# A change to a kernel

A Trainium2 kernel in raw Bass. Each change is traced through the code before it is run; then its result is given, and at the end why.

## The inputs

From the reference program:

~~~python
D_MODEL = 1024
BATCH = 1
SEQ = 512
DEPTH = 1
CHUNK = 64
N_MEM = 256
EPS = 1e-6
A_HEADS = 16
A_KV_HEADS = 2
A_HEAD_DIM = 64
A_GROUP = A_HEADS // A_KV_HEADS
WINDOW = 128
WIN_CHUNKS = WINDOW // CHUNK
KEY_SPAN = WIN_CHUNKS * CHUNK
REL_BUCKETS = 32
REL_MAX_DIST = WINDOW
X_HEADS = 4
X_HEAD_DIM = 128
POOL_WINDOWS = (2, 4, 8, 16)
POOL_GROUPS = len(POOL_WINDOWS)
POOL_GROUP_DIM = 128
POOL_WIDTH = POOL_GROUPS * POOL_GROUP_DIM
N_BRANCH = 3
D_FF = -(-8 * D_MODEL // 768) * 256
A_Q = A_HEADS * A_HEAD_DIM
A_KV = A_KV_HEADS * A_HEAD_DIM
X_Q = X_HEADS * X_HEAD_DIM
IN_COLS = A_Q + 2 * A_KV + X_Q + POOL_WIDTH + N_BRANCH * D_MODEL
kernel_name = "hybrid_swa_sink_pool_memxattn_block"
_drawn_inputs = setup_inputs
def setup_inputs(seed: int = 0) -> dict:
    key = jax.random.key(seed)
    ks = jax.random.split(key, 24)
    f32 = jnp.float32
    def nrm(k, shape, fan_in):
        return jax.random.normal(k, shape, f32) * (fan_in ** -0.5)
    def gain(k, shape):
        return jnp.ones(shape, f32) + 0.02 * jax.random.normal(k, shape, f32)
    L = DEPTH
    return {
        "x": jax.random.normal(ks[0], (BATCH, SEQ, D_MODEL), f32),
        "mem": jax.random.normal(ks[1], (BATCH, N_MEM, D_MODEL), f32),
        "norm_mix_pre": gain(ks[2], (L, D_MODEL)),
        "norm_mix_post": gain(ks[3], (L, D_MODEL)),
        "norm_mem": gain(ks[4], (L, D_MODEL)),
        "w_in": nrm(ks[5], (L, D_MODEL, IN_COLS), D_MODEL),
        "rel_bias": 0.1 * jax.random.normal(ks[6], (REL_BUCKETS, A_HEADS), f32),
        "attn_sinks": 0.5 * jax.random.normal(ks[7], (L, A_HEADS), f32),
        "w_mem_kv": nrm(ks[8], (L, D_MODEL, 2 * X_Q), D_MODEL),
        "w_pool_map": nrm(ks[9], (L, POOL_GROUPS, POOL_GROUP_DIM, POOL_GROUP_DIM), POOL_GROUP_DIM),
        "pool_scale": gain(ks[10], (L, POOL_WIDTH)),
        "w_branch_a": nrm(ks[11], (L, A_Q, D_MODEL), A_Q),
        "w_branch_x": nrm(ks[12], (L, X_Q, D_MODEL), X_Q),
        "w_branch_p": nrm(ks[13], (L, POOL_WIDTH, D_MODEL), POOL_WIDTH),
        "w_out": nrm(ks[14], (L, D_MODEL, D_MODEL), D_MODEL),
        "norm_ffn_pre": gain(ks[15], (L, D_MODEL)),
        "norm_ffn_post": gain(ks[16], (L, D_MODEL)),
        "w_ffn_gate": nrm(ks[17], (L, D_MODEL, D_FF), D_MODEL),
        "w_ffn_up": nrm(ks[18], (L, D_MODEL, D_FF), D_MODEL),
        "w_ffn_down": nrm(ks[19], (L, D_FF, D_MODEL), D_FF),
    }
def setup_inputs(seed=0):
    import zlib
    import numpy as np
    out = dict(_drawn_inputs(seed))
    spreads = {}
    factors = {'norm_mix_pre': 3.073,
     'norm_mix_post': 3.653,
     'norm_mem': 8.0,
     'rel_bias': 14.997,
     'attn_sinks': 64.0,
     'pool_scale': 9.841,
     'norm_ffn_pre': 3.447,
     'norm_ffn_post': 51.976}
    for name, (base, spread) in spreads.items():
        noise = np.random.default_rng([zlib.crc32(name.encode()), seed]).standard_normal(out[name].shape)
        drawn = base * np.exp(spread * noise) if base else spread * noise
        out[name] = __import__('jax').numpy.asarray(drawn.astype(out[name].dtype))
    for name, factor in factors.items():
        out[name] = (out[name] * factor).astype(out[name].dtype)
    return out
~~~

## The kernel

This version passes the check below. Parts that the changes do not touch are left out, as marked.

~~~python
import math
from contextlib import ExitStack
import numpy as np
import concourse.bass as bass
from concourse import mybir
F32 = mybir.dt.float32
F32R = mybir.dt.float32r
BF16 = mybir.dt.bfloat16
ALU = mybir.AluOpType
ACT = mybir.ActivationFunctionType
AX_X = mybir.AxisListType.X
P = 128
SEQ, D, N_MEM = 512, 1024, 256
TT, MT, KT = SEQ // P, N_MEM // P, D // P
CHUNK = 64
NC_ = SEQ // CHUNK
A_HEADS, HD, GROUPS = 16, 64, 2
KEYS = 2 * CHUNK
X_HEADS = 4
# ... lines 20 to 30 left out
PIN_COL = QX_COL + X_HEADS * P
GATE_COL = PIN_COL + 4 * P
A_UNITS = GROUPS * NC_ // 2
X_UNITS = X_HEADS
# ... lines 35 to 51 left out
    large = exact + (np.log(np.maximum(n, 1) / exact) / np.log(KEYS / exact) * (nb - exact)).astype(np.int32)
    ids = (rel > 0) * nb + np.where(n < exact, n, np.minimum(large, nb - 1))
    cuts = [0] + [i for i in range(1, len(ids)) if ids[i] != ids[i - 1]] + [len(ids)]
    return [(a, b, int(ids[a])) for a, b in zip(cuts, cuts[1:])]
def products():
# ... lines 57 to 63 stand in the diff
    steps += [[("pin", g)] for g in range(4)]
    def gates(jp):
        return [[("gate", 6 * jp + 2 * b + i)] for b in range(3) for i in range(2)]
    def merge(jp):
        a = [[("a", 2 * jp)], [("a", 2 * jp + 1)]]
        return a + [[("p", j), ("x", j)] for j in (2 * jp, 2 * jp + 1)]
    steps += gates(0) + gates(1)
    steps += merge(0) + gates(2) + merge(1) + gates(3) + merge(2) + merge(3)
    steps[MEM_SUM].append(("mem_sum", 0))
    steps[MEM_SUM + 2].append(("mem_scale", 0))
    first = steps.index([("pin", 0)])
    for g in range(4):
        steps[first + 3 + 2 * g].append(("map", g))
    n = len(steps)
    stream = [("step", s) for s in range(n)]
    for c, at in ((1, n - 2), (0, n - 6)):
        stream[at:at] = [("out", 2 * c), ("out", 2 * c + 1)]
    stream += [("out", k) for k in range(4, KT)]
    stream += [("ffn", e) for e in range(4)]
    stream += [("down", k) for k in range(FT)]
    return steps, stream
def encoder_block(nc, x, mem_t, g_mix_pre, g_mix_post, g_mem, w_in, rel_bias, sinks, w_mem_kv, w_pool_map,
                  pool_scale, w_branch_a, w_branch_x, w_branch_p, w_out, g_ffn_pre, g_ffn_post,
                  w_gate, w_up, w_down, out):
    steps, stream = plan()
    NS = len(steps)
    tiles = [t for s in steps for t in s]
    tile_no = {t: n for n, t in enumerate(tiles)}
    step_end = np.cumsum([len(s) for s in steps]).tolist()
    at_stream = {g: n for n, g in enumerate(stream)}
    UNIT0 = steps.index([("q", 5)])
    copied_kinds = ("mem", "k", "v", "q", "qx", "pin", "gate")
    copied_no, merged_no = {}, {}
    for t in tiles:
        d = copied_no if t[0] in copied_kinds else merged_no
        d[t] = len(d) + 1
    def ap(t, offset, pattern):
        return bass.AP(t.tensor, t.offset + offset, pattern)
    def row_bcast(v, n=D):
        return ap(v, 0, [[0, P], [1, n]])
    BASE = 16512
    def sb(name, kb, shape, dt=F32):
# ... lines 106 to 113 stand in the diff
    k_dup = sb("k_dup", 96, [P, GROUPS, CHUNK + SEQ])
    v_c = sb("v_c", 100.5, [P, NC_, P])
    raw_early = sb("raw_early", 104.5, [P, 2, 1024])
    bias = sb("bias", 104.5, [P, GROUPS, 4, KEYS])
    mv = sb("mv", 108.5, [P, MT, X_HEADS, P])
# ... lines 119 to 121 left out
    mrg_hi, mrg_lo = sb("mrg_hi", 96, [P, KT, SEQ], F32R), sb("mrg_lo", 112, [P, KT, SEQ], F32R)
    oa_hi, oa_lo = sb("oa_hi", 128, [P, 8, SEQ], F32R), sb("oa_lo", 144, [P, 8, SEQ], F32R)
    x_in = sb("x_in", 128, [P, TT, D])
    memT_in = sb("memT_in", 144, [P, KT, N_MEM])
    square0 = sb("square0", 152, [P, D])
    mem_sq = sb("mem_sq", 160, [P, KT, N_MEM])
    diag = sb("diag", 168, [P, MT, P])
# ... lines 129 to 135 stand in the diff
    qx = sb("qx", 192, [P, X_HEADS, SEQ])
    mk = sb("mk", 200, [P, X_HEADS, N_MEM])
    mixed = [sb(f"mixed{i}", 192 + 2 * i, [P, SEQ]) for i in range(2)]
    part = sb("part", 200, [P, SEQ])
    out_at = [40, 48, 56, 64, 72, 80, 88, 196]
    wo_hi = [sb(f"wo_hi{k}", a, [P, D], F32R) for k, a in enumerate(out_at)]
    wo_lo = [sb(f"wo_lo{k}", a + 4, [P, D], F32R) for k, a in enumerate(out_at)]
    x1 = sb("x1", 128, [P, TT, D])
    g_post_b = sb("g_post_b", 144, [P, D])
    h2 = {}
    for i, b in enumerate(("B11", "B21", "B12", "B22")):
        h2[b] = [sb(f"{b}_{part}", 148 + 8 * i + 4 * m, [P, 4, 2 * P], F32R) for m, part in enumerate(("hi", "lo"))]
    for i, b in enumerate(("T1", "T2", "T3", "T4")):
        h2[b] = [sb(f"{b}_{part}", 40 + 8 * i + 4 * m, [P, 4, 2 * P], F32R) for m, part in enumerate(("hi", "lo"))]
    y = [sb(f"y{i}", 180 + 4 * i, [P, D]) for i in range(2)]
    g_ffn_pre_b = sb("g_ffn_pre_b", 188, [P, D])
    f = sb("f", 84, [P, FT, SEQ])
    plain = {b: sb(f"{b}_f32", 112 + 4 * i, [P, 4, 2 * P]) for i, b in enumerate(("B11", "B21", "B12", "B22"))}
    plain |= {b: sb(f"{b}_f32", 96 + 4 * i, [P, 4, 2 * P]) for i, b in enumerate(("T1", "T2", "T3", "T4"))}
    sums = [sb("sum_odd", 180, [P, 4, 2 * P]), sb("sum_even", 184, [P, 4, 2 * P])]
    op_at = [72, 76, 80, 16, 20, 24, 28]
    op_slot = [[sb(f"op{i}_{part}", a, [P, 4, 2 * P], F32R) for a, part in zip(at, ("hi", "lo"))]
               for i, at in enumerate(((72, 76), (80, 192), (16, 20), (24, 28)))]
    up_out, gate_out = sb("up_out", 32, [P, 2, SEQ]), sb("gate_out", 36, [P, 2, SEQ])
    kept = {u: sb(u, 196 + 2 * n, [P, 2, 2 * P]) for n, u in enumerate(("U1", "U2", "U3"))}
    y_post = [sb(f"y_post{i}", 32 + 4 * i, [P, D]) for i in range(2)]
    down_at = [180, 188, 148, 156, 48, 40, 56, 64, 172]
    ND = len(down_at)
    wd_hi = [sb(f"wd_hi{k}", a, [P, D], F32R) for k, a in enumerate(down_at)]
# ... lines 165 to 171 left out
    ident = sb("ident", 206, [P, P])
# ... lines 173 to 186 left out
    rstd = small("rstd", [P, 20])
# ... lines 188 to 195 left out
    NORM_X, NORM_MIX, NORM_POST, NORM_MEM = 0, TT, 3 * TT, 4 * TT
    norm_parts = [1] * NORM_MIX + [2, 1] * TT + [2] * TT
    norm_part = [sum(norm_parts[:n]) for n in range(len(norm_parts))]
    with ExitStack() as ctx:
        pair = [ctx.enter_context(nc.psum_tensor(f"pair{i}", [P, 2, SEQ], F32)) for i in range(4)]
        def bk(i):
            return pair[i // 2][:, i % 2, :]
        def row_bank(t, h):
            return bk(2 * PAIR_OF[t] + h)
# ... lines 205 to 207 left out
        for n, t in enumerate(tiles):
            step = next(i for i, end in enumerate(step_end) if n < end)
            free = 3 if UNIT0 - 2 <= step <= UNIT0 + 2 * UNITS + 1 else 4
            last = {b: m for m, b in enumerate(bank_of)}
            b = min(range(free), key=lambda i: last.get(i, -1))
            bank_of.append(b)
            bank_before[n] = last.get(b)
        last_in_o_bank = max(n for n, b in enumerate(bank_of) if b == O_BANK and n < step_end[UNIT0])
        first_in_o_bank = min(n for n, b in enumerate(bank_of) if b == O_BANK and n >= step_end[UNIT0])
# ... lines 217 to 223 stand in the diff
        gain_loaded = {n: sem(f"gain_{n}") for n in ("mem", "pre", "post", "ffn_pre", "ffn_post")}
        rel_loaded, rel_built, rel_saved, bias_loaded = (sem(n) for n in ("rel_loaded", "rel_built", "rel_saved", "bias_loaded"))
        smalls_loaded = sem("smalls_loaded")
        consts_ready, pads_ready, warmed = sem("consts_ready"), sem("pads_ready"), sem("warmed")
        ones_ready = sem("ones_ready")
        pool_chain, vec_chain = sem("pool_chain"), sem("vec_chain")
        weights_hi, weights_split = sem("weights_hi"), sem("weights_split")
        half_in, half_hi, half_split = sem("half_in"), sem("half_hi"), sem("half_split")
        mem_hi_done, mem_split = sem("mem_hi_done"), sem("mem_split")
        mem_squared, mem_summed, mem_rstd_ready, diag_ready = (sem(n) for n in ("mem_squared", "mem_summed", "mem_rstd_ready", "diag_ready"))
        squares_summed, rstd_ready = sem("squares_summed"), sem("rstd_ready")
        rows_normed, rows_turned, turned_hi, turned_split = (sem(n) for n in ("rows_normed", "rows_turned", "turned_hi", "turned_split"))
# ... lines 236 to 241 stand in the diff
        out_full, rows_gained, x1_ready = sem("out_full"), sem("rows_gained"), sem("x1_ready")
        ffn_full, silu_ready, f_ready, f_hi_done, f_split = (sem(n) for n in ("ffn_full", "silu_ready", "f_ready", "f_hi_done", "f_split"))
        plain_ready, t_hi_done, t_split = sem("plain_ready"), sem("t_hi_done"), sem("t_split")
        block_in = {b: sem(f"{b}_in") for b in ("A11", "A12", "A21", "A22")}
        sums_ready = sem("sums_ready")
        ops_hi, ops_split, product_done = sem("ops_hi"), sem("ops_split"), sem("product_done")
        kept_ready, blocks_out, silu_done = sem("kept_ready"), sem("blocks_out"), sem("silu_done")
        down_used, down_full, result_ready, stored = (sem(n) for n in ("down_used", "down_full", "result_ready", "stored"))
# ... lines 250 to 254 left out
        def chunk_halves(first):
# ... lines 256 to 261 left out
            else:
                t, i = steps[n][0]
                if t == "p":
                    return [v[:, :, P * i:P * i + 2 * P] for v in (wp_v, wx_v)]
                if t == "mem":
# ... lines 267 to 269 left out
                elif t == "gate":
                    v, col = w_in_v, GATE_COL + D * (i % 6 // 2) + 2 * P * (i // 6)
# ... lines 272 to 276 left out
        def raw_view(s):
            r = raw_of(s // 2)
            if stream[s][0] in ("out", "down"):
                return r[:, s % 2, :]
            return r[:, :, :].rearrange("p a (k c) -> p (a k) c", c=2 * P)[:, :, P * (s % 2):P * (s % 2) + P]
        def split_at(s):
            kind, n = stream[s]
            if kind == "step":
                return w_hi[n % 3][:, :, :], w_lo[n % 3][:, :, :]
            if kind == "ffn":
                return w_hi[n % 4][:, :, :], w_lo[n % 4][:, :, :]
            if kind == "out":
                return wo_hi[n][:, :], wo_lo[n][:, :]
            return wd_hi[n % ND][:, :], wd_lo[n % ND][:, :]
# ... lines 291 to 297 stand in the diff
                eng.wait_ge(tile_full, len(tiles))
                eng.wait_ge(mrg_split, KT)
            elif kind == "ffn" and n < 3:
                eng.wait_ge(tile_full, len(tiles))
            elif kind == "ffn" and n == 3:
                eng.wait_ge(out_full, TT)
            elif kind == "down" and n < 2:
                if n == 0:
                    eng.wait_ge(ops_split, OPS * PAIRS)
                else:
                    eng.wait_ge(product_done, OPS * (PAIRS - 1) + 6)
            elif kind == "down" and n < ND:
                eng.wait_ge(product_done, OPS * (PAIRS - 1) + n - 1)
# ... lines 311 to 317 stand in the diff
            elif s % 2 == 0:
                eng.wait_ge(raw_in[s // 2 % 2], raw_count(s // 2))
            wait_split_free(eng, s)
            eng.activation(split_at(s)[0], raw_view(s), ACT.Copy).then_inc(weights_hi, 1)
        def split_lo(eng, s):
            eng.wait_ge(weights_hi, s + 1)
            hi, lo = split_at(s)
            eng.tensor_tensor(lo, raw_view(s), hi.bitcast(F32), ALU.subtract).then_inc(weights_split, 1)
        def stream_upto(step):
            return at_stream[("step", min(step + 2, NS - 1))] + 1
# ... lines 328 to 331 left out
        def unit_at(step, phase):
            u, r = divmod(step - UNIT0, 2)
            return u if r == phase and 0 <= u < UNITS else None
        def o_at(u, hi):
            kind, a, b = unit_of(u)
            if kind == "a":
                at = 2 * CHUNK * b
                v = (oa_hi if hi else oa_lo)[:, 4 * a:4 * a + 4, at:at + 2 * CHUNK]
                return v.rearrange("p j (c t) -> p c j t", c=2)
            return (ox_hi if hi else ox_lo)[:, a, :]
        def o_psum(u):
            v = bk(O_BANK)
            return v.rearrange("p (c j t) -> p c j t", c=2, j=4) if u < A_UNITS else v
        def turned_at(e, hi):
            return (hT_hi if hi else hT_lo)[:, e, :]
# ... lines 347 to 353 stand in the diff
            return raw[i][:, :, :].rearrange("p a (k c) -> p (a k) c", c=2 * P)
        def block_of(name):
            if name[0] == "S":
                return sums[(int(name[1]) + 1) % 2][:, :, :]
            k = 4 * (int(name[2]) - 1)
# ... lines 359 to 367 left out
        def h2_at(t, h, hi):
            return h2[f"B{h + 1}{t // 2 + 1}"][0 if hi else 1][:, :, P * (t % 2):P * (t % 2) + P]
        block = ctx.enter_context(nc.Block())
        @block.sync
        def _(sp):
            chunks = len(stream) // 2
            def load_half(c, h, signal):
                src, dst = chunk_halves(stream[2 * c])[h], raw_of(c)[:, h, :]
                if len(src.shape) == 3:
                    dst = dst.rearrange("p (k n) -> p k n", k=4)
                sp.dma_start(dst, src).then_inc(signal, 16)
            def load_chunk(c):
# ... lines 380 to 386 stand in the diff
            for h, signal in enumerate((half_in, raw_in[0])):
                sp.dma_start(memT_in[:, 4 * h:4 * h + 4, :], mem_t[:, 4 * h:4 * h + 4, :]).then_inc(mem_loaded[h], 16)
                load_half(0, h, signal)
            load_chunk(1)
# ... lines 391 to 405 left out
            for i in range(4 * GROUPS):
# ... lines 407 to 410 left out
                g, pr = divmod(i, 4)
# ... lines 412 to 418 left out
            sp.wait_ge(tile_full, len(tiles))
# ... lines 420 to 430 left out
            sp.wait_ge(weights_split, FFN0 + 2)
            load_block("A11", 1)
            load_block("A12", 1)
            sp.wait_ge(weights_split, FFN0 + 4)
# ... lines 435 to 447 left out
            for c in range(first_down, chunks):
# ... lines 449 to 452 left out
                else:
                    sp.wait_ge(weights_split, 2 * c - 2)
# ... lines 455 to 462 left out
        def _(pool):
            pool.memset(ident[:, :], 0.0).then_inc(pool_chain, 1)
            pool.memset(ones[:, :], 1.0).then_inc(ones_ready, 1)
            pool.memset(inv_d[:, :], 1.0 / D).then_inc(ones_ready, 1)
# ... lines 467 to 492 left out
            for m in range(MT):
                c = NORM_MEM + m
                pool.tensor_tensor(rstd[:, c:c + 1], meansq[:, c:c + 1], minus_half[:, :], ALU.pow).then_inc(mem_rstd_ready, 1)
            pool.wait_ge(rows_turned, E_V)
# ... lines 497 to 499 left out
            for g, w in enumerate(POOL_WINDOWS):
                src = pooled[g % 2]
                pool.wait_ge(tile_copied, copied_no[("pin", g)])
                if g >= 1:
                    pool.wait_ge(tile_full, tile_no[("map", g - 1)] + 1)
# ... lines 505 to 512 left out
                pool.tensor_tensor(diff[:, PAD:], diff[:, PAD:], src[:, PAD:], ALU.subtract).then_inc(pool_diff_ready, 1)
# ... lines 514 to 516 left out
            pool.wait_ge(rows_turned, E_V + 2 * TT)
            for t in (1, 2):
                pool.wait_ge(turned_split, E_V + 2 * t + 2)
# ... lines 520 to 528 left out
        def _(act):
# ... lines 530 to 538 left out
            def turn_hi(e):
                act.wait_ge(rows_turned, e + 1)
                act.activation(turned_at(e, True), bk(4 + e % 4), ACT.Copy, scale=g_pre_c[:, e:e + 1]).then_inc(turned_hi, 1)
            def probsT_copy(u):
                act.wait_ge(probs_turned, u + 1)
                act.activation(probs[:, :, :], turned[:, :, :].rearrange("p a (b k) -> p (a b) k", b=4), ACT.Copy)\
                   .then_inc(probsT_ready, 1)
            def exps(u):
# ... lines 547 to 553 left out
                else:
                    flat = probs[:, :, :].rearrange("p (t m) k -> p t (m k)", t=4)
                    for i in range(4):
                        at = N_MEM * (i % 2)
                        ins = act.activation(flat[:, i, :], scores[:, i // 2, at:at + N_MEM], ACT.Exp,
                                             bias=neg_max[:, i:i + 1], scale=X_SCALE, accum_out=row_sum[:, i:i + 1])
                    ins.then_inc(exps_done, 1)
            def o_hi(u):
                act.wait_ge(o_full, u + 1)
                act.activation(o_at(u, True), o_psum(u), ACT.Copy).then_inc(o_hi_done, 1)
            def take(t):
                kind, i = t
                n = tile_no[t]
# ... lines 567 to 573 stand in the diff
                    for g in range(GROUPS):
                        for half in range(2):
                            ins = act.activation(k_dup[64 * half:64 * half + 64, g, CHUNK:],
                                                 src[64 * g:64 * g + 64, :], ACT.Copy)
                    ins.then_inc(tile_copied, 1)
                elif kind == "v":
                    act.activation(vT[:, CHUNK:], src, ACT.Copy).then_inc(tile_copied, 1)
                elif kind == "q":
                    act.activation(q[:, i // 2, :, i % 2, :], src.rearrange("p (c t) -> p c t", c=NC_), ACT.Copy)\
                        .then_inc(tile_copied, 1)
                elif kind == "qx":
                    act.activation(qx[:, i, :], src, ACT.Copy).then_inc(tile_copied, 1)
                elif kind == "pin":
                    if i >= 2:
                        act.wait_ge(pool_diff_ready, i - 1)
                    act.wait_ge(rows_turned, E_V)
                    act.activation(pooled[i % 2][:, PAD:], src, ACT.Copy).then_inc(tile_copied, 1)
                elif kind == "gate":
                    if i >= 12:
                        act.wait_ge(mrg_split, 2 * (i // 6) - 2)
                    act.activation(gates[:, i % 12, :], src, ACT.Copy).then_inc(tile_copied, 1)
                elif kind == "map":
                    act.activation(op_hi[:, i, :], src, ACT.Copy, scale=scale_p[:, i:i + 1]).then_inc(map_hi_done, 1)
            def sigmoids(j):
                for b in range(3):
                    i = 6 * (j // 2) + 2 * b + j % 2
                    act.wait_ge(tile_copied, copied_no[("gate", i)])
                    v = gates[:, i % 12, :]
                    act.activation(v, v, ACT.Sigmoid).then_inc(sigmoid_ready, 1)
            def merged_hi(j):
                act.wait_ge(mixed_ready, j + 1)
                act.activation(mrg_hi[:, j, :], mixed[j % 2][:, :], ACT.Copy).then_inc(mrg_hi_done, 1)
# ... lines 606 to 609 left out
            act.wait_ge(gain_loaded["mem"], 16)
            for h, (loaded, n, done_hi) in enumerate(((half_in, 16, half_hi), (raw_in[0], 16, weights_hi))):
                act.wait_ge(mem_loaded[h], 16)
                for k in range(4 * h, 4 * h + 4):
                    act.activation(memT_hi[:, k, :], memT_in[:, k, :], ACT.Copy, scale=g_mem_c[:, k:k + 1])\
                       .then_inc(mem_hi_done, 1)
                act.wait_ge(loaded, n)
# ... lines 617 to 623 stand in the diff
                if s >= 2 and steps[s - 2][0][0] == "p":
                    merged_hi(steps[s - 2][0][1])
                if s - 1 == X_TURNS[-1]:
                    turned_x(1)
                while done < stream_upto(s):
                    split_hi(act, done)
                    done += 1
                if unit_at(s, 1) is not None:
                    probsT_copy(unit_at(s, 1))
                if s >= 1:
                    for t in steps[s - 1]:
                        if t in copied_no or t[0] == "map":
# ... lines 636 to 647 left out
                if steps[s][0][0] == "a":
                    sigmoids(steps[s][0][1])
            for j in (KT - 2, KT - 1):
                merged_hi(j)
            def h2_hi(t):
                for h in range(2):
                    act.wait_ge(rows_turned, E_V + 2 * t + h + 1)
# ... lines 655 to 671 left out
            def operand_hi(j, m):
# ... lines 673 to 677 left out
                act.activation(op_slot[m % 4][0][:, :, :], op_source(m), ACT.Copy).then_inc(ops_hi, 1)
            def t_hi(b, n):
                act.wait_ge(plain_ready, n)
                act.activation(h2[b][0][:, :, :], plain[b][:, :, :], ACT.Copy).then_inc(t_hi_done, 1)
            def plain_copy(t):
                act.wait_ge(out_full, TT)
                for h in range(2):
                    act.wait_ge(turned_split, E_V + 2 * t + h + 1)
                    act.activation(plain[f"B{h + 1}{t // 2 + 1}"][:, :, P * (t % 2):P * (t % 2) + P], as4(row_bank(t, h)),
                                   ACT.Copy).then_inc(plain_ready, 1)
            def keep(u):
                act.activation(kept[u][:, :, :], both("A"), ACT.Copy).then_inc(kept_ready, 1)
# ... lines 690 to 692 left out
            def down_f_hi(k):
# ... lines 694 to 698 left out
                act.activation(df_hi[k % NF][:, :], f[:, k, :], ACT.Copy).then_inc(f_hi_done, 1)
# ... lines 700 to 712 left out
            act.activation(gate_out[:, 0, :], bk(2), ACT.Silu).then_inc(silu_ready, 1)
            act.wait_ge(ffn_full, 4)
            act.activation(gate_out[:, 1, :], bk(3), ACT.Silu).then_inc(silu_ready, 1)
# ... lines 716 to 758 left out
        def _(dve):
# ... lines 760 to 764 left out
            def norm_rows(dst, src, n, gain):
                dve.wait_ge(rstd_ready, n + 1)
                dve.scalar_tensor_tensor(out=dst, in0=src, scalar=rstd[:, n:n + 1], in1=gain, op0=ALU.mult,
                                         op1=ALU.mult).then_inc(rows_normed, 1)
            def turn_lo(e):
                dve.wait_ge(turned_hi, e + 1)
                dve.scalar_tensor_tensor(out=turned_at(e, False), in0=bk(4 + e % 4), scalar=g_pre_c[:, e:e + 1],
                                         in1=turned_at(e, True).bitcast(F32), op0=ALU.mult, op1=ALU.subtract)\
                   .then_inc(turned_split, 1)
# ... lines 774 to 781 left out
            def maxima(u):
                kind, a, b = unit_of(u)
                dve.wait_ge(scores_full, u + 1)
                if kind == "a":
# ... lines 786 to 791 left out
                    for c in range(2):
                        dve.scalar_tensor_tensor(out=probs[:, 4 * c:4 * c + 4, :].rearrange("p (a b) k -> p a (b k)", a=2),
                                                 in0=scores[:, :, 2 * KEYS * c:2 * KEYS * c + 2 * KEYS], scalar=A_SCALE,
                                                 in1=bias[:, a, :, :].rearrange("p (a b) k -> p a (b k)", a=2),
                                                 op0=ALU.mult, op1=ALU.add).then_inc(scores_read, 1)
# ... lines 797 to 803 left out
                    dve.tensor_scalar(neg_max[:, :], row_max[:, :], -1.0, None, ALU.mult).then_inc(neg_max_ready, 1)
# ... lines 805 to 830 left out
            def merge(t):
# ... lines 832 to 835 left out
                dve.wait_ge(tile_full, n + 1)
# ... lines 837 to 839 left out
                dst = mixed[j % 2] if kind == "a" else part
                dve.tensor_tensor(dst[:, :], bk(bank_of[n]), gate, ALU.mult).then_inc(tile_merged, 1)
# ... lines 842 to 853 left out
            def mem_evicted(t):
# ... lines 855 to 857 left out
                dve.wait_ge(tile_full, n + 1)
                if kind == "mem_sum":
                    c = NORM_MEM
                    dve.tensor_scalar(meansq[:, c:c + MT], src[:, 0:MT], 1.0, EPS, ALU.mult, ALU.add).then_inc(tile_merged, 1)
                else:
                    dve.wait_ge(tile_copied, copied_no[("mem", X_HEADS - 1)])
                    scale = ap(src, 0, [list(src.ap[0]), [0, X_HEADS], [1, N_MEM]])
                    dve.tensor_tensor(mk[:, :, :], mk[:, :, :], scale, ALU.mult).then_inc(tile_merged, 1)
# ... lines 866 to 874 left out
            def mem_diagonal():
                for m in range(MT):
                    dve.wait_ge(mem_rstd_ready, m + 1)
                    dve.tensor_scalar(diag[:, m, :], ident[:, :], rstd[:, NORM_MEM + m:NORM_MEM + m + 1], None, ALU.mult)\
                       .then_inc(diag_ready, 1)
            dve.wait_ge(gain_loaded["mem"], 16)
            for h, (hi_done, signal) in enumerate(((half_hi, half_split), (weights_hi, weights_split))):
                for k in range(4 * h, 4 * h + 4):
                    dve.wait_ge(mem_hi_done, k + 1)
                    dve.scalar_tensor_tensor(out=memT_lo[:, k, :], in0=memT_in[:, k, :], scalar=g_mem_c[:, k:k + 1],
                                             in1=memT_hi[:, k, :].bitcast(F32), op0=ALU.mult, op1=ALU.subtract)\
                       .then_inc(mem_split, 1)
                ks = slice(4 * h, 4 * h + 4)
                for i in range(2):
                    dve.wait_ge(hi_done, i + 1)
# ... lines 890 to 896 stand in the diff
                if s >= 2 and steps[s - 2][0][0] == "p":
                    merged_lo(steps[s - 2][0][1])
                if unit_at(s, 0) is not None:
                    maxima(unit_at(s, 0))
                if unit_at(s, 1) is not None:
# ... lines 902 to 904 left out
                while done < stream_upto(s):
                    split_lo(dve, done)
                    done += 1
                for t in X_NORMS.get(s, ()):
                    dve.wait_ge(rstd_ready, NORM_X + t + 1)
                    dve.tensor_scalar(x_in[:, t, :], x_in[:, t, :], rstd[:, NORM_X + t:NORM_X + t + 1], None, ALU.mult)\
                       .then_inc(rows_normed, 1)
                if s >= 1:
                    for t in steps[s - 1]:
# ... lines 914 to 925 left out
                if s == 1:
                    dve.wait_ge(rel_loaded, 16)
                    ranges = bucket_ranges()
                    for n, (a, b, bucket) in enumerate(ranges):
                        ins = dve.tensor_copy(rel_row[:, a:b], relT[:, bucket:bucket + 1].to_broadcast([A_HEADS, b - a]))
                        if n == len(ranges) - 1:
                            ins = dve.memset(rel_row[:, b:192], 0.0)
                    ins.then_inc(rel_built, 1)
# ... lines 934 to 946 stand in the diff
                merged_lo(j)
            def gained(t, h, n, number, y=y):
                dve.wait_ge(squares_summed, norm_part[n] + h + 1)
                dve.tensor_tensor(y[t % 2][:, 512 * h:512 * h + 512], row_bank(t, h),
                                  g_post_b[:, 512 * h:512 * h + 512], ALU.mult).then_inc(rows_gained, 1)
                dve.wait_ge(rows_gained, number)
            def add_rows(t, n, lo, hi, y=y):
                return dve.scalar_tensor_tensor(out=x1[:, t, lo:hi], in0=y[t % 2][:, lo:hi], scalar=rstd[:, n:n + 1],
                                                in1=x1[:, t, lo:hi], op0=ALU.mult, op1=ALU.add)
            def h2_lo(t):
                for h in range(2):
                    dve.wait_ge(turned_hi, E_X + 2 * t + h + 1)
                    dve.tensor_tensor(h2_at(t, h, False), as4(row_bank(t, h)), h2_at(t, h, True).bitcast(F32),
                                      ALU.subtract).then_inc(turned_split, 1)
            while done < at_stream[("ffn", 0)]:
                split_lo(dve, done)
                done += 1
            dve.wait_ge(gain_loaded["post"], 16)
            dve.wait_ge(gain_loaded["ffn_pre"], 16)
            for t in range(TT):
# ... lines 967 to 969 left out
                if t >= 2:
                    dve.wait_ge(rows_turned, E_V + 2 * t - 2)
# ... lines 972 to 974 left out
                add_rows(t, NORM_MIX + 2 * t, 0, D).then_inc(x1_ready, 1)
# ... lines 976 to 979 left out
            def operand_lo(j, m):
                hi, lo = op_slot[m % 4]
                dve.wait_ge(ops_hi, op_number(j, m))
                dve.tensor_tensor(lo[:, :, :], op_source(m), hi[:, :, :].bitcast(F32), ALU.subtract).then_inc(ops_split, 1)
# ... lines 984 to 1000 left out
            def t_lo(b, number):
                hi, lo = h2[b]
                dve.wait_ge(t_hi_done, number)
                dve.tensor_tensor(lo[:, :, :], plain[b][:, :, :], hi[:, :, :].bitcast(F32), ALU.subtract).then_inc(t_split, 1)
            def first_f(i):
                dve.wait_ge(silu_ready, i + 1)
                dve.tensor_tensor(f[:, i, :], gate_out[:, i, :], bk(i), ALU.mult).then_inc(f_ready, 1)
# ... lines 1008 to 1010 left out
            def f_out(j):
                dve.wait_ge(silu_done, j)
                dve.tensor_tensor(f_pair(j), up_out[:, :, :], gate_out[:, :, :], ALU.mult).then_inc(f_ready, 2)
# ... lines 1014 to 1090 left out
        def _(pe):
            def three(dst, whi, wlo, xhi, xlo, first, last, swap=False, onto=False):
                pairs = [(whi, xhi), (whi, xlo), (wlo, xhi)]
                if swap:
                    pairs = [(xhi, whi), (xhi, wlo), (xlo, whi)]
                for n, (a, b) in enumerate(pairs):
                    ins = pe.matmul(dst, a, b, start=first and n == 0, stop=last and n == 2,
                                    skip_group_check=onto)
                return ins
            def turn_to(dst, src):
                for i in range(4):
                    ins = pe.transpose(dst[:, P * i:P * i + P], src[:, P * i:P * i + P], ident[:, :])
                ins.then_inc(rows_turned, 1)
            def turn_x(e):
                pe.wait_ge(rows_normed, TT)
                if e >= 4:
                    pe.wait_ge(turned_split, e - 3)
                for t in range(TT):
                    ins = pe.transpose(bk(4 + e % 4)[:, P * t:P * t + P], x_in[:, t, P * e:P * e + P], ident[:, :])
                ins.then_inc(rows_turned, 1)
            def tile(t, s, midway=None):
                kind, i = t
                n = tile_no[t]
                dst = bk(bank_of[n])
                if n == first_in_o_bank:
                    pe.wait_ge(o_split, UNITS)
                elif bank_before[n] is not None:
                    before = tiles[bank_before[n]]
                    if before in copied_no:
                        pe.wait_ge(tile_copied, copied_no[before])
                    else:
                        pe.wait_ge(tile_merged, merged_no[before])
                if kind == "map":
                    pe.wait_ge(pool_diff_ready, i + 1)
                    pe.matmul(dst, w_map[:, i, :], diff_at(i)[:, PAD:], start=True, stop=True).then_inc(tile_full, 1)
                    return
                if kind == "mem_sum":
                    pe.wait_ge(mem_summed, 1)
                    for m in range(MT):
                        ins = pe.matmul(dst[:, m:m + 1], mem_sq[:, 0, P * m:P * m + P], inv_d[:, :], start=True, stop=True)
                    ins.then_inc(tile_full, 1)
                    return
                if kind == "mem_scale":
                    pe.wait_ge(diag_ready, MT)
                    for m in range(MT):
                        ins = pe.matmul(dst[:, P * m:P * m + P], ones[:, :], diag[:, m, :], start=True, stop=True)
# ... lines 1137 to 1143 stand in the diff
                    xhi, xlo = {"a": (oa_hi, oa_lo), "p": (op_hi, op_lo), "x": (ox_hi, ox_lo)}[kind]
                else:
                    xhi, xlo = hT_hi, hT_lo
                if kind == "a":
                    pe.wait_ge(o_split, A_UNITS)
                if kind == "p":
                    pe.wait_ge(tile_merged, merged_no[("map", 3)])
                if kind == "x":
# ... lines 1152 to 1157 stand in the diff
                    ins = three(dst, whi[:, k, :], wlo[:, k, :], xhi[:, kx, :], xlo[:, kx, :],
                                k == ks[0], k == ks[-1])
                    if midway and k == ks[5 * len(ks) // 8 - 1]:
                        midway()
                ins.then_inc(tile_full, 1)
            def first_tiles():
                for h, signal in enumerate((half_split, weights_split)):
                    for i in range(2):
                        pe.wait_ge(signal, i + 1)
                        for k in range(4 * h, 4 * h + 4):
                            if i == 0:
                                pe.wait_ge(mem_split, k + 1)
                            ins = three(bk(i)[:, 0:N_MEM], w_hi[i][:, k, :], w_lo[i][:, k, :], memT_hi[:, k, :],
                                        memT_lo[:, k, :], k == 0, k == KT - 1)
                        if h == 1:
                            ins.then_inc(tile_full, 1)
            def unit_scores(u):
# ... lines 1175 to 1177 left out
                else:
                    pe.wait_ge(turned_split, E_V)
                if u > A_UNITS:
                    pe.wait_ge(exps_done, u)
                if kind == "a":
                    pe.wait_ge(tile_copied, copied_no[("q", 4 * a + 3)])
                    for n in range(8):
                        c, j, half = n // 4, n // 2 % 2, n % 2
                        pr, lo = 2 * half + j, 64 * half
                        at, ch = KEYS * (2 * c + pr % 2), 2 * b + c
                        ins = pe.matmul(scores[:, pr // 2, at:at + KEYS],
                                        q[lo:lo + 64, 2 * a + pr % 2, ch, :, :].rearrange("p j t -> p (j t)"),
                                        k_dup[lo:lo + 64, a, CHUNK * ch:CHUNK * ch + KEYS], start=True, stop=True)
                else:
                    pe.wait_ge(tile_copied, copied_no[("qx", a)])
                    pe.wait_ge(tile_merged, merged_no[("mem_scale", 0)])
                    for i in range(4):
                        at = N_MEM * (i % 2)
                        ins = pe.matmul(scores[:, i // 2, at:at + N_MEM], qx[:, a, P * i:P * i + P], mk[:, a, :],
                                        start=True, stop=True)
                ins.then_inc(scores_full, 1)
            def unit_turn(u):
# ... lines 1200 to 1202 left out
                for i in range(8):
                    at = i if u < A_UNITS else 4 * (i % 2) + i // 2
                    ins = pe.transpose(turned[:, at // 4, P * (at % 4):P * (at % 4) + P], probs[:, i, :], ident[:, :])
                ins.then_inc(probs_turned, 1)
            def unit_out(u):
# ... lines 1208 to 1211 left out
                else:
                    pe.wait_ge(tile_copied, copied_no[tiles[last_in_o_bank]])
                if kind == "a":
                    for c in range(2):
                        for half in range(2):
                            i = 4 * c + 2 * half
                            ins = pe.matmul(bk(O_BANK)[64 * half:64 * half + 64, 2 * P * c:2 * P * c + 2 * P],
# ... lines 1219 to 1224 stand in the diff
                ins.then_inc(o_full, 1)
            def warm_up(n, bank):
                for _ in range(n):
                    pe.transpose(bk(bank)[:, 0:P], ident[:, :], ident[:, :])
# ... lines 1229 to 1232 left out
            for s in range(2, NS):
# ... lines 1234 to 1238 left out
                for t in steps[s]:
                    tile(t, s, midway)
                    midway = None
                if s in X_TURNS:
                    b = X_TURNS.index(s)
                    for e in range(4 * b, 4 * b + 4):
# ... lines 1245 to 1256 stand in the diff
                        for i in range(4):
                            c = 4 * half + i
                            ins = pe.transpose(bk(4 + e % 4)[:, P * i:P * i + P], vT[:, CHUNK * c:CHUNK * c + P], ident[:, :])
                        ins.then_inc(rows_turned, 1)
# ... lines 1261 to 1264 left out
            for t in range(TT):
                if t == 1:
                    pe.wait_ge(tile_merged, merged_no[tiles[-1]])
                for k in range(KT):
                    if t == 0:
                        pe.wait_ge(weights_split, at_stream[("out", k)] + 1)
                        pe.wait_ge(mrg_split, k + 1)
                    for h in range(2):
                        ins = three(row_bank(t, h), wo_hi[k][:, 512 * h:512 * h + 512], wo_lo[k][:, 512 * h:512 * h + 512],
                                    mrg_hi[:, k, P * t:P * t + P], mrg_lo[:, k, P * t:P * t + P],
                                    k == 0, k == KT - 1, swap=True)
# ... lines 1276 to 1278 left out
            def ffn_part(e, half):
                for k in range(KT):
                    xhi, xlo = h2[f"B{k // 4 + 1}{half + 1}"]
                    ins = three(bk(e)[:, 2 * P * half:2 * P * half + 2 * P], w_hi[e][:, k, :], w_lo[e][:, k, :],
                                xhi[:, k % 4, :], xlo[:, k % 4, :], k == 0, k == KT - 1)
                return ins
            for i in range(4):
                if i == 3:
                    turn_h2(TT - 1)
                pe.wait_ge(weights_split, FFN0 + i + 1)
                pe.wait_ge(turned_split, E_V + (4 if i < 2 else 6))
                ffn_part(i, 0)
            pe.wait_ge(turned_split, E_V + 8)
# ... lines 1292 to 1334 left out
            for k in range(FT - TAIL):
                pe.wait_ge(weights_split, at_stream[("down", k)] + 1)
# ... lines 1337 to 1344 left out
            for t in range(TT):
                for h in range(2):
                    for k in range(FT - TAIL, FT):
                        if t == 0 and h == 0:
                            pe.wait_ge(weights_split, at_stream[("down", k)] + 1)
# ... lines 1350 to 1381 left out
~~~

## The check

Each version is built for the chip and then run in the instruction-level simulator with its race detector on. The run must end, and the outputs must be finite and agree with the reference within bounds. A version can fail by a data race, a semaphore race, a deadlock, NaN or inf, wrong values, a read of memory that it has not written, or a refusal by the build. The simulator fills memory that was never written with NaN and refuses most reads of bytes that still belong to an earlier tile. The race detector takes semaphore waits and drains, with what follows from them, as order. Queue order serves between TensorE's matmuls and transposes, except in the row-tile case below; on another engine it does not order a compute instruction's write after an earlier compute instruction's read, whatever the distance. It also counts as data races, when nothing orders them, two engines on one PSUM bank and 32-partition quadrant, reads included; two matmuls from different row tiles of one tiling mode into one bank and quadrant; and two Pool instructions in which different Q7 cores both read or both write the same 16 partitions, the cores being counted from each operand's start partition. A wait on an engine's compute instruction covers its earlier compute instructions. Most reads of SBUF or PSUM bytes last written under another tensor's name are refused, padding included.

## Change 1, to the kernel above

~~~diff
--- before.py
+++ after.py
@@ -57,7 +57,7 @@
     return [("P1", "A11", "B11", "A"), ("P2", "A12", "B21", "B"), ("P6", "S2", "T2", "A"), ("P5", "S1", "T1", "C"),
             ("P7", "S3", "T3", "A"), ("P4", "A22", "T4", "D"), ("P3", "S4", "B22", "C")]
 def plan():
-    steps = [[("mem", h)] for h in (4, 5, 6, 7, 0, 1, 2, 3)]
+    steps = [[("mem", h)] for h in range(8)]
     steps += [[("k", 0)], [("v", 0)]]
     steps += [[("q", j)] for j in range(8)]
     steps += [[("qx", h)] for h in range(X_HEADS)]
@@ -106,8 +106,9 @@
         return nc.alloc_sbuf_tensor_at(name, shape, dt, offset=BASE + int(kb * KB))
     raw = [sb(f"raw{i}", 8 * i, [P, 2, 1024]) for i in range(2)]
     narrow_at = [16, 24, 32, 196]
-    w_hi = [sb(f"w_hi{i}", a, [P, 8, P], F32R) for i, a in enumerate(narrow_at)]
-    w_lo = [sb(f"w_lo{i}", a + 4, [P, 8, P], F32R) for i, a in enumerate(narrow_at)]
+    w_ring = sb("w_ring", narrow_at[0], [P, 3, 2, 8, P], F32R)
+    w_hi = [w_ring[:, i, 0, :, :] for i in range(3)] + [sb("w_hi3", narrow_at[3], [P, 8, P], F32R)]
+    w_lo = [w_ring[:, i, 1, :, :] for i in range(3)] + [sb("w_lo3", narrow_at[3] + 4, [P, 8, P], F32R)]
     hT_hi, hT_lo = sb("hT_hi", 40, [P, KT, SEQ], F32R), sb("hT_lo", 56, [P, KT, SEQ], F32R)
     memT_hi, memT_lo = sb("memT_hi", 72, [P, KT, N_MEM], F32R), sb("memT_lo", 80, [P, KT, N_MEM], F32R)
     gates = sb("gates", 72, [P, 12, SEQ])
@@ -129,7 +130,7 @@
     q = sb("q", 160, [P, 4, NC_, 2, CHUNK])
     ox_hi, ox_lo = sb("ox_hi", 160, [P, 4, SEQ], F32R), sb("ox_lo", 168, [P, 4, SEQ], F32R)
     op_hi, op_lo = sb("op_hi", 176, [P, 4, SEQ], F32R), sb("op_lo", 184, [P, 4, SEQ], F32R)
-    mvT = sb("mvT", 176, [P, X_HEADS, N_MEM])
+    mv_raw = sb("mv_raw", 176, [P, MT, X_HEADS, P])
     rel_row = sb("rel_row", 180, [A_HEADS, 192])
     bias_back = sb("bias_back", 184, [P, GROUPS, 4, KEYS])
     relT = sb("relT", 181, [A_HEADS, REL_BUCKETS])
@@ -217,7 +218,7 @@
         def sem(name):
             return ctx.enter_context(nc.semaphore(name))
         raw_in = [sem(f"raw_in{i}") for i in range(2)]
-        early_in = sem("early_in")
+        early_in, second_in = sem("early_in"), sem("second_in")
         mem_loaded = [sem(f"mem_loaded{i}") for i in range(2)]
         x_loaded = [sem(f"x_loaded{i}") for i in range(TT)]
         x_again = [sem(f"x_again{i}") for i in range(TT)]
@@ -236,6 +237,7 @@
         tile_full, tile_copied, tile_merged = sem("tile_full"), sem("tile_copied"), sem("tile_merged")
         scores_full, scores_read, neg_max_ready, exps_done = (sem(n) for n in ("scores_full", "scores_read", "neg_max_ready", "exps_done"))
         probs_ready, probs_turned, probsT_ready = (sem(n) for n in ("probs_ready", "probs_turned", "probsT_ready"))
+        mv_ready = sem("mv_ready")
         o_full, o_hi_done, o_split = sem("o_full"), sem("o_hi_done"), sem("o_split")
         pool_diff_ready, map_hi_done = sem("pool_diff_ready"), sem("map_hi_done")
         sigmoid_ready, mixed_ready, mrg_hi_done, mrg_split = (sem(n) for n in ("sigmoid_ready", "mixed_ready", "mrg_hi_done", "mrg_split"))
@@ -291,7 +293,7 @@
         def wait_split_free(eng, s):
             kind, n = stream[s]
             if kind == "step" and n >= 3:
-                eng.wait_ge(tile_full, step_end[n - 3])
+                eng.wait_ge(tile_full, step_end[n - 3 + (n - 3 in MV_FIRST)])
             elif kind == "out" and n < 4:
                 eng.wait_ge(tile_full, tile_no[("gate", 23)] + 1)
             elif kind == "out":
@@ -311,7 +313,7 @@
             elif kind == "down":
                 eng.wait_ge(down_used, n - ND + 1)
         def raw_count(c):
-            return 32 * (c // 2 + 1) - (0 if c % 2 else 16 if c == 0 else 48)
+            return 32 * (c // 2 + 1) - (16 if c < 2 or c % 2 else 48)
         def split_hi(eng, s):
             if s == 4:
                 eng.wait_ge(early_in, 32)
@@ -347,7 +349,8 @@
         def as4(v):
             return v.rearrange("p (j q) -> p j q", j=4)
         E_X = KT
-        E_MV, E_V = E_X + 2, E_X + 4
+        E_MV, E_V = E_X, E_X + 2
+        MV_FIRST = (4, 6)
         FFN0 = at_stream[("ffn", 0)]
         UP, GATE = FFN0 // 2 % 2, 1 - FFN0 // 2 % 2
         def whole_chunk(i):
@@ -380,7 +383,7 @@
                 if c >= 3:
                     sp.wait_ge(weights_split, 2 if c == 4 else 2 * c - 2)
                 for h in range(2):
-                    load_half(c, h, early_in if c == 2 else raw_in[c % 2])
+                    load_half(c, h, early_in if c == 2 else second_in if c == 1 and h == 0 else raw_in[c % 2])
             def load_x(t):
                 sp.dma_start(x_in[:, t, :], x[P * t:P * t + P, :]).then_inc(x_loaded[t], 16)
             sp.dma_start(g_mem_c[:, :], g_mem).then_inc(gain_loaded["mem"], 16)
@@ -567,7 +570,8 @@
                 src = bk(bank_of[n])
                 act.wait_ge(tile_full, n + 1)
                 if kind == "mem":
-                    dst = mk[:, i, :] if i < X_HEADS else mvT[:, i - X_HEADS, :]
+                    c, m = divmod(i - X_HEADS, 2)
+                    dst = mk[:, i, :] if i < X_HEADS else mv_raw[:, m, 2 * c:2 * c + 2, :].rearrange("p h d -> p (h d)")
                     act.activation(dst, src[:, 0:N_MEM], ACT.Copy).then_inc(tile_copied, 1)
                 elif kind == "k":
                     act.wait_ge(pads_ready, 2)
@@ -617,7 +621,11 @@
                 ks = slice(4 * h, 4 * h + 4)
                 for i in range(2):
                     act.activation(split_at(i)[0][:, ks, :], raw_view(i)[:, ks, :], ACT.Copy).then_inc(done_hi, 1)
-            done = 2
+            act.wait_ge(second_in, 16)
+            act.activation(split_at(2)[0][:, 0:4, :], raw_view(2)[:, 0:4, :], ACT.Copy).then_inc(half_hi, 1)
+            act.wait_ge(raw_in[1], 16)
+            act.activation(split_at(2)[0][:, 4:8, :], raw_view(2)[:, 4:8, :], ACT.Copy).then_inc(weights_hi, 1)
+            done = 3
             for s in range(NS):
                 if unit_at(s - 2, 0) is not None:
                     o_hi(unit_at(s - 2, 0))
@@ -890,7 +898,12 @@
                     hi, lo = split_at(i)
                     dve.tensor_tensor(lo[:, ks, :], raw_view(i)[:, ks, :], hi[:, ks, :].bitcast(F32), ALU.subtract)\
                        .then_inc(signal, 1)
-            done = 2
+            hi, lo = split_at(2)
+            for ks, hi_done, n, signal in ((slice(0, 4), half_hi, 3, half_split), (slice(4, 8), weights_hi, 3, weights_split)):
+                dve.wait_ge(hi_done, n)
+                dve.tensor_tensor(lo[:, ks, :], raw_view(2)[:, ks, :], hi[:, ks, :].bitcast(F32), ALU.subtract)\
+                   .then_inc(signal, 1)
+            done = 3
             for s in range(NS):
                 if unit_at(s - 2, 0) is not None:
                     o_lo(unit_at(s - 2, 0))
@@ -934,13 +947,13 @@
                 if s == 11:
                     for e in range(E_X, E_V):
                         dve.wait_ge(rows_turned, e + 1)
-                        if e < E_MV:
-                            c = NORM_MEM + e - E_X
-                            ins = dve.tensor_scalar(mv[:, e - E_X, :, :], as4(bk(4 + e % 4)), rstd[:, c:c + 1], None,
-                                                    ALU.mult)
-                        else:
-                            ins = dve.tensor_copy(v_c[:, 4 * (e - E_MV):4 * (e - E_MV) + 4, :], as4(bk(4 + e % 4)))
-                        ins.then_inc(turned_split, 1)
+                        dve.tensor_copy(v_c[:, 4 * (e - E_MV):4 * (e - E_MV) + 4, :], as4(bk(4 + e % 4)))\
+                           .then_inc(turned_split, 1)
+                    dve.wait_ge(tile_copied, copied_no[("mem", 7)])
+                    for m in range(MT):
+                        c = NORM_MEM + m
+                        dve.tensor_scalar(mv[:, m, :, :], mv_raw[:, m, :, :], rstd[:, c:c + 1], None, ALU.mult)\
+                           .then_inc(mv_ready, 1)
             for t in steps[NS - 1]:
                 merge(t)
             for j in (KT - 2, KT - 1):
@@ -1137,7 +1150,21 @@
                     ins.then_inc(tile_full, 1)
                     return
                 whi, wlo = w_hi[s % 3], w_lo[s % 3]
-                pe.wait_ge(weights_split, at_stream[("step", s)] + 1)
+                if s == 2:
+                    pe.wait_ge(half_split, 3)
+                else:
+                    pe.wait_ge(weights_split, at_stream[("step", s)] + 1)
+                if kind == "mem" and i >= X_HEADS:
+                    m = i % 2
+                    pe.wait_ge(weights_split, at_stream[("step", s - m)] + 2)
+                    slot = (s - m) % 3
+                    w = w_ring[:, slot:slot + 2, :, :, :]
+                    for k in range(KT):
+                        ins = three(dst[:, 0:2 * P], w[:, :, 0, k, :], w[:, :, 1, k, :],
+                                    memT_hi[:, k, P * m:P * m + P], memT_lo[:, k, P * m:P * m + P],
+                                    k == 0, k == KT - 1, swap=True)
+                    ins.then_inc(tile_full, 1)
+                    return
                 if kind == "mem":
                     xhi, xlo, dst = memT_hi, memT_lo, dst[:, 0:N_MEM]
                 elif kind in ("a", "p", "x"):
@@ -1152,6 +1179,8 @@
                     pe.wait_ge(o_split, UNITS)
                 ks = {"p": range(4), "x": range(4, 8)}.get(kind, range(8))
                 for k in ks:
+                    if s == 2 and k == 4:
+                        pe.wait_ge(weights_split, 3)
                     kx = k - 4 if kind == "x" else k
                     if kind == "k":
                         pe.wait_ge(turned_split, k + 1)
@@ -1219,6 +1248,7 @@
                                             v_c[:, 2 * b + c, 64 * a:64 * a + 64], probs[:, i:i + 2, :],
                                             start=True, stop=True)
                 else:
+                    pe.wait_ge(mv_ready, MT)
                     for m in range(MT):
                         ins = pe.matmul(bk(O_BANK), mv[:, m, a, :], probs[:, 4 * m:4 * m + 4, :],
                                         start=(m == 0), stop=(m == MT - 1))
@@ -1245,12 +1275,6 @@
                         turn_x(e)
                 if s == 10:
                     pe.wait_ge(tile_copied, copied_no[("v", 0)])
-                    for m in range(MT):
-                        e = E_X + m
-                        pe.wait_ge(turned_split, e - 3)
-                        for h in range(X_HEADS):
-                            ins = pe.transpose(bk(4 + e % 4)[:, P * h:P * h + P], mvT[:, h, P * m:P * m + P], ident[:, :])
-                        ins.then_inc(rows_turned, 1)
                     for half in range(2):
                         e = E_MV + half
                         pe.wait_ge(turned_split, e - 3)
~~~

### Trace

1. The hunks, in order.
- `plan`: mem tiles run 0..7, keys at steps 0-3, values at steps 4-7.
- `w_ring` [P,3,2,8,P] F32R at 16 KiB replaces `w_hi0..2` and `w_lo0..2`; slot 3 stays at 196.
- `mvT` becomes `mv_raw` [P,MT,X_HEADS,P] at 176.
- New semaphores `second_in` and `mv_ready`.
- `wait_split_free`: the index shifts by `(n - 3 in MV_FIRST)`.
- `raw_count`: new offsets.
- `E_MV, E_V = E_X, E_X + 2`; `MV_FIRST = (4, 6)`.
- `load_chunk`: chunk 1 half 0 signals `second_in`.
- `take`: value tiles are copied into `mv_raw`.
- ACT and DVE preambles: stream item 2 is split in halves, `done = 3`.
- DVE at s == 11: `v_c` copies, then `mv` from `mv_raw`.
- PE `tile`: half waits at s == 2, swapped value products over two ring slots.
- `unit_out` waits `mv_ready`.
- PE at s == 10: the `mvT` transposes are removed.

2. Ring layout. Each [8,P] block of 4-byte elements is 4 KiB. Slot i hi lies at 16+8i, lo at 20+8i, ending at 40 where `hT_hi` begins. These are the old addresses. `mv_raw` is 2·4·128·4 = 4096 B, from 176 to 180, ending at `rel_row`. `w_hi[i][:, k, :]` now indexes an AP twice; `bk(i)[:, 0:N_MEM]` uses the same form. `op_slot` at 16..32 keeps its own names and is written by `operand_hi` and `operand_lo` before use.

3. `raw_count`. `raw_in[1]` now gets 16 from chunk 1 and 32 each from chunks 3, 5 and on, so 16, 48, 80. The formula gives c=1: 32-16 = 16; c=3: 64-16 = 48; c=5: 96-16 = 80. For `raw_in[0]`, c=0 gives 16, c=4 gives 96-48 = 48, c=6 gives 80; these values are unchanged. Can a later DMA meet the wait `raw_in[1] >= 16`? Chunk 3 is issued after `weights_split >= 4`, which follows ACT's `weights_hi` 3, itself after that wait. Only chunk 1 half 1 can supply the 16.

4. Item 3 goes through `split_hi` with s odd, so it has no DMA wait of its own. The ACT waits on `second_in` and `raw_in[1]` precede it on the queue and cover both halves of `raw[1]`. `raw_view(2)[:, 0:4, :]` is `a = 0`, the half that `load_half(1, 0, ...)` fills.

5. Counts for item 2. ACT raises `half_hi` to 2 at h=0 and to 3 with the new copy; `weights_hi` goes to 2, then 3. DVE waits for 3 on each and raises `half_split` to 3 and `weights_split` to 3. Item 3 then waits `weights_hi >= 4` in `split_lo`, matching s+1. PE at s=2 waits `half_split >= 3` for k 0..3 of slot 2 and `weights_split >= 3` at k=4. Each semaphore has one incrementing engine. `at_stream[("step", s)]` equals s here, since the "out" items are inserted near the end.

6. Value products, slots and waits.
- s=4: m=0, slot 1, reads slots 1 and 2 (items 4, 5), waits `weights_split >= 6`.
- s=5: m=1, slot 4%3 = 1, the same slots and wait.
- s=6: slot 0, reads slots 0 and 1 (items 6, 7), waits 8.
- s=7: slot 6%3 = 0, waits 8.

`slot:slot + 2` never passes 3.

7. Is a slot overwritten while still read? `step_end` is 1,2,3,4,5,... up to `MEM_SUM`, whose value is left out.
- Item 6 enters slot 0 after `step_end[3]`; step 3 was its last reader.
- Item 7 enters slot 1, read by steps 4 and 5; n-3 = 4 is in `MV_FIRST`, so it waits `step_end[5]`.
- Item 8 enters slot 2, last read in step 5, and waits `step_end[5]`.
- Item 9 enters slot 0, read in steps 6 and 7, and waits `step_end[7]`.
- Item 10 enters slot 1, last read in step 7, and waits `step_end[7]`.

The DVE lo write follows through `weights_hi`. `MV_FIRST` is bound later in the same function, before any engine body calls the helper.

8. Do the longer waits close a cycle? ACT at loop s splits up to item s+2 and then takes step s-1.
- s=3: item 5 waits step 2. PE step 4 needs items 4 and 5, both done by s=3.
- s=4: item 6 waits step 3, then take step 3.
- s=5: item 7 waits step 5. With four banks step 5 reuses the bank of step 1, copied at s=2.
- s=6: item 8 waits step 5, then take step 5.
- s=7: item 9 waits step 7, which needs item 7 and a bank.

If `mem_sum` and `mem_scale` both precede step 7's tile, its bank belongs to a tile four back. With both extras placed at steps 5 and 7 or earlier, that is step 4's tile or `mem_sum`, released by ACT at s ≤ 6 or by DVE. DVE at s=6 does `split_lo(8)` and then evicts `mem_sum` or `mem_scale` if one is at step 5, before it blocks on item 9 at s=7. On SP, chunk 3 needs 4, chunk 4 needs 2, chunk 5 needs `weights_split >= 8`, which DVE reaches at s=5. No cycle appears in the printed waits.

9. Matmul legality and values. With `swap=True` the pairs are (arg4, arg2), (arg4, arg3), (arg5, arg2), with the `memT` operand stationary: (memT_hi, w_hi), (memT_hi, w_lo), (memT_lo, w_hi). The stationary operand is [128,128] F32R. The moving operand is [128,2,128] F32R with slot step 2048 elements, below the 16-bit step limit that the Trainium skill's "SBUF — State Buffer" page gives, and inside one partition row. The output has 256 fp32 columns in one bank, with `start` only on the first matmul. It holds memory rows m·128.. by heads (2c, 2c+1). In `take`, i=4 gives c=0,m=0; i=5 gives c=0,m=1; i=7 gives c=1,m=1. `mv_raw[:, m, 2c:2c+2, :]` is 256 contiguous elements, matching `src[:, 0:N_MEM]`. Tile i sits at step i, so `m = i % 2` and `s - m` agree. All four regions of `mv_raw` are written. The column map in `chunk_halves` for "mem" is left out; it keys on the even tile of each pair, and the pairs (0,1)..(6,7) persist.

10. `mv`. DVE waits `tile_copied >= copied_no[("mem", 7)]` = 8 before reading `mv_raw`; ACT alone raises it. The scalar `rstd[:, NORM_MEM+m]` is per memory row, now the partition axis, and `mem_diagonal` waited `mem_rstd_ready` earlier on DVE. `mv` at 108.5 overlaps `raw_early`, whose reads ended with item 5; DVE's later waits on `weights_hi` and `rows_turned` follow PE's wait on `weights_split >= 6`. PE reads `mv` after `mv_ready >= 2`. `mem_scale` waits `copied_no[("mem", 3)]` = 4, still the last key tile.

11. Who next overwrites `mv_raw`? `op_hi` at 176 is written at the "map" steps. The `pooled` buffers are left out; their writer waits `rows_turned >= E_V`, which formerly covered PE's reads of `mvT` and does not cover DVE's new read. The "pin" take comes at step 22 or later, after ACT's `exps`, which follow DVE's `maxima`, issued after s=11; a wait on a DVE instruction covers its earlier ones. Pool's wait `rows_turned, E_V` guards lines left out, a memset of padding being the open case.

12. Removed block and renumbering. The waits `turned_split >= 5, 6` go. The V transposes become e=8,9 in banks 4,5 and wait `turned_split >= 5, 6`, which free those banks from turns 4 and 5. Banks 6,7 were freed by the old waits 7 and 8; `unit_scores` waits `turned_split >= E_V` = 10, covering them. `h2_lo` waits `turned_hi >= E_X + 2t + h + 1`, unchanged. DVE runs e=8,9 into `v_c` 0:4 and 4:8.

13. Weighing. No certain fault was found. The riskiest new access is the overwrite of slots 1 and 0 while the paired value tile reads them, closed by `step_end[n - 3 + (n - 3 in MV_FIRST)]`. The open points are Pool's unseen writes near 176 and the position of `MEM_SUM`. The forecast is that the version passes.

Verdict before the run: it passes the check (chance of passing: 70 in 100).

### Result

The version passed the check. It also gave the right result on a Trainium2 chip.

## Why change 1 passed

A near version read memory that it had not written, or went out of bounds:

~~~text
RuntimeError: Attempt to read data for sbuf tensor w_pair1_91 (id: 48) accessed memory that's potentially conflicting with
  - w_hi1_52 (line 106, 
~~~

From that version to this one:

~~~diff
--- before.py
+++ after.py
@@ -107,6 +107,7 @@
     raw = [sb(f"raw{i}", 8 * i, [P, 2, 1024]) for i in range(2)]
     narrow_at = [16, 24, 32, 196]
-    w_hi = [sb(f"w_hi{i}", a, [P, 8, P], F32R) for i, a in enumerate(narrow_at)]
-    w_lo = [sb(f"w_lo{i}", a + 4, [P, 8, P], F32R) for i, a in enumerate(narrow_at)]
+    w_ring = sb("w_ring", narrow_at[0], [P, 3, 2, 8, P], F32R)
+    w_hi = [w_ring[:, i, 0, :, :] for i in range(3)] + [sb("w_hi3", narrow_at[3], [P, 8, P], F32R)]
+    w_lo = [w_ring[:, i, 1, :, :] for i in range(3)] + [sb("w_lo3", narrow_at[3] + 4, [P, 8, P], F32R)]
     hT_hi, hT_lo = sb("hT_hi", 40, [P, KT, SEQ], F32R), sb("hT_lo", 56, [P, KT, SEQ], F32R)
     memT_hi, memT_lo = sb("memT_hi", 72, [P, KT, N_MEM], F32R), sb("memT_lo", 80, [P, KT, N_MEM], F32R)
@@ -131,5 +132,4 @@
     op_hi, op_lo = sb("op_hi", 176, [P, 4, SEQ], F32R), sb("op_lo", 184, [P, 4, SEQ], F32R)
     mv_raw = sb("mv_raw", 176, [P, MT, X_HEADS, P])
-    w_pair = [sb(f"w_pair{i}", a, [P, 2, 2 * D], F32R) for i, a in enumerate(narrow_at[:2])]
     rel_row = sb("rel_row", 180, [A_HEADS, 192])
     bias_back = sb("bias_back", 184, [P, GROUPS, 4, KEYS])
@@ -1158,7 +1158,8 @@
                     m = i % 2
                     pe.wait_ge(weights_split, at_stream[("step", s - m)] + 2)
-                    w = w_pair[(s - m) % 3]
+                    slot = (s - m) % 3
+                    w = w_ring[:, slot:slot + 2, :, :, :]
                     for k in range(KT):
-                        ins = three(dst[:, 0:2 * P], w[:, :, P * k:P * k + P], w[:, :, D + P * k:D + P * k + P],
+                        ins = three(dst[:, 0:2 * P], w[:, :, 0, k, :], w[:, :, 1, k, :],
                                     memT_hi[:, k, P * m:P * m + P], memT_lo[:, k, P * m:P * m + P],
                                     k == 0, k == KT - 1, swap=True)
~~~

The riskiest new access is the value product, whose moving operand spans two adjacent weight slots in one access pattern. The rule that decides it is the check's own: most reads of bytes last written under another tensor's name are refused.

The near version read the two slots through an alias, `w_pair[(s - m) % 3]`, laid over `narrow_at[:2]`, while `split_hi` and `split_lo` wrote those bytes as `w_hi{i}` and `w_lo{i}`. At s = 4, (4 - 0) % 3 = 1 selects `w_pair1`, at 24 KiB with 2 · 2048 · 4 B = 16 KiB, so 24 to 40. Its first 4 KiB are `w_hi1`. The message, cut off in print after its first entry, names that pair: `w_pair1_91` against `w_hi1_52`. The addresses were the intended ones; only the name differed. That version on a chip: not run.

This version declares one tensor, `w_ring = sb("w_ring", narrow_at[0], [P, 3, 2, 8, P], F32R)`, and makes `w_hi` and `w_lo` for slots 0 to 2 views of it. The read `w_ring[:, slot:slot + 2, :, :, :]` therefore meets bytes written under its own name, after `weights_split` reaches 6 or 8. The kernel before the change needed no such care: each tile read one slot under the name that wrote it. Slot reuse is held off by `step_end[n - 3 + (n - 3 in MV_FIRST)]`.

The trace in hindsight. Steps 2, 6 and 7 decided it: ring layout, slots, split waits and reuse waits. The trace never said that the shared name `w_ring` is what makes the two-slot read acceptable, which is the risk the near version exposed; it ranked slot overwrite first instead. Step 8 rested on the left-out `MEM_SUM`, step 9 on the left-out column map in `chunk_halves`, and step 11 on the left-out `pooled` placement and Pool lines. The pass settles all three: no deadlock, correct values, and no race reported on `mv_raw`.

To carry over. When a change reads several separately named buffers through one wider access pattern, check that the writers and the reader use views of the same declared tensor, not an alias at the same offset. Then recount the reuse waits for every slot that the wider read now holds longer.
